# A change to a kernel

A Trainium2 kernel in raw Bass. Each change is traced through the code before it is run; then its result is given, and at the end why.

## The inputs

From the reference program:

~~~python
D_MODEL = 1024
BATCH = 1
SEQ = 512
DEPTH = 2
HEAD_DIM = 64
EPS = 1e-6
N_BRANCH = 3
CONV_WIDTH = D_MODEL
CONV_KERNEL = 31
RET_HEADS = 4
RET_QK_DIM = D_MODEL // RET_HEADS
RET_V_DIM = 2 * RET_QK_DIM
RET_CHUNK = 128
RET_THETA = 10000.0
ATTN_HEADS = D_MODEL // HEAD_DIM
ATTN_KV_HEADS = 4
ATTN_WINDOW = 128
ATTN_BLOCK = 128
ROPE_THETA = 500000.0
ROPE_DIM = HEAD_DIM // 4
IN_SPLITS = (
    2 * CONV_WIDTH,
    CONV_WIDTH,
    RET_HEADS * RET_QK_DIM,
    RET_HEADS * RET_QK_DIM,
    RET_HEADS * RET_V_DIM,
    RET_HEADS * RET_V_DIM,
    ATTN_HEADS * HEAD_DIM,
    ATTN_KV_HEADS * HEAD_DIM,
    ATTN_KV_HEADS * HEAD_DIM,
    ATTN_HEADS * HEAD_DIM,
    N_BRANCH * D_MODEL,
)
IN_WIDTH = sum(IN_SPLITS)
DEPTH_2 = 1
CHUNK = 64
GM_BLOCK = 128
GM_GROUP_DIM = 128
GM_WIDTH = D_MODEL
GM_GROUPS = GM_WIDTH // GM_GROUP_DIM
HG_DK = 128
HG_DV = 128
HG_HEADS = D_MODEL // 128
HG_KWIDTH = HG_HEADS * HG_DK
HG_WIDTH = HG_HEADS * HG_DV
HG_CHUNK = 16
def setup_inputs(seed=0):
    out = dict(first_inputs(seed))
    for name, value in second_inputs(seed + 1).items():
        if name != "x":
            out[name + "_2"] = value
    return out
def setup_inputs(seed=0):
    import zlib
    import numpy as np
    out = dict(_drawn_inputs(seed))
    spreads = {}
    factors = {'conv_b': 3.066,
     'conv_ln_g': 5.144,
     'conv_ln_b': 5.909,
     'q_norm_g': 8.0,
     'k_norm_g': 8.0,
     'attn_sink': 8.0}
    for name, (base, spread) in spreads.items():
        noise = np.random.default_rng([zlib.crc32(name.encode()), seed]).standard_normal(out[name].shape)
        drawn = base * np.exp(spread * noise) if base else spread * noise
        out[name] = __import__('jax').numpy.asarray(drawn.astype(out[name].dtype))
    for name, factor in factors.items():
        out[name] = (out[name] * factor).astype(out[name].dtype)
    return out
~~~

## The kernel

This version passes the check below. Parts that the changes do not touch are left out, as marked.

~~~python
import concourse.bass as bass
from concourse import mybir
from contextlib import ExitStack
P = 128
T = 512
PRIMED = 1
D = 1024
NT = D // P
DEPTH = 2
TAPS = 31
# ... lines 11 to 16 stand in the diff
SEGMENTS = (16, 32, 64, 128)
FF = 2816
FF_GROUPS = (8, 8, 6)
ALPHA = 2.0 ** 0.25
RMS_EPS = 1e-6
LN_EPS = 1e-5
LAYER_GROUPS = 39
LAYER_USES = 43
GLU, QKV0, RET, RET3, ATT, ATT_OUT, CONV_GATE, CONV_OUT, RET_GATE, W_OUT = (
    (0, 0), (4, 4), (6, 6), (18, 21), (21, 25), (25, 29), (29, 33), (31, 35), (35, 39), (37, 41))
BLOCK_G = DEPTH * LAYER_GROUPS
BLOCK_U = DEPTH * LAYER_USES
HG, GM_V, HG_OUT, GM_U, GM_OUT, MIX_OUT, PLE = (0, 8, 10, 14, 16, 20, 22)
N_SLABS = 4 * BLOCK_G + 4 * 22 + 2 + 8 + 2 * 22 + 8 * 3
C_NORM, C_CB, C_CG, C_CLB = 0, 8, 16, 24
C_DW = 32
C_BG = C_DW + 8 * TAPS
C_QG, C_KG = C_BG + 24, C_BG + 25
# ... lines 35 to 37 left out
B_LN0, B_IN, B_GM, B_LB, B_OG, B_LN1, B_LN2, B_PLE = 0, 16, 80, 96, 112, 120, 136, 152
NVEC2 = 160
U_SIZE = 14208
U_A, U_B, U_C, U_VT, U_SG, U_T, U_VF, U_DT = 0, 2048, 4096, 6144, 8192, 10240, 12288, 13312
def build(nc, ins, out, xsave):
    f32, f32r, i16, i32 = mybir.dt.float32, mybir.dt.float32r, mybir.dt.int16, mybir.dt.int32
    A = mybir.ActivationFunctionType
    O = mybir.AluOpType
    AX = mybir.AxisListType.X
    ctx = ExitStack()
    with ctx:
        def sb(name, shape, dt=f32):
            return ctx.enter_context(nc.sbuf_tensor(name, shape, dt))
        raw = sb("raw", [P, 2, NT * P])
# ... lines 52 to 57 left out
        cv = sb("cv", [P, NT, VW])
        yr = sb("yr", [P, NT, T])
        tab = sb("tab", [P, 2, T])
        amask = sb("amask", [P, 3 * P])
        ident = sb("ident", [P, P])
        ones = sb("ones", [P, P])
        blk64 = sb("blk64", [P, P])
        rot = sb("rot", [P, P])
        vec = sb("vec", [P, NVEC])
        vec2 = sb("vec2", [P, NVEC2])
# ... lines 68 to 70 left out
        U = sb("U", [P, U_SIZE])
        gem = ctx.enter_context(nc.psum_tensor("gem", [P, 4, T], f32))
        xp = ctx.enter_context(nc.psum_tensor("xp", [P, 4, T], f32))
# ... lines 74 to 85 left out
        QK, OT, ST, SG, TT, VF = (tiles(U_A, 4), tiles(U_B, 4), tiles(U_C, 4), tiles(U_SG, 4),
                                  tiles(U_T, 4), tiles(U_VF, 2))
        VT = tiles(U_VT, 4)
        DT = U[:, U_DT:U_DT + 896]
        RS = U[:, U_DT:U_DT + T]
# ... lines 91 to 94 left out
        NORMED = [KA[:, 0, :], KA[:, 1, :]] + QR
# ... lines 96 to 99 left out
        PTA, PTB, PTC = U[:, U_C + 2 * T:U_C + 3 * T], U[:, U_C + 3 * T:U_C + 3 * T + 3 * P], \
            U[:, U_VT + 2 * T:U_VT + 2 * T + 3 * P]
# ... lines 102 to 107 stand in the diff
        KES, QDS = (dict(zip(SEGMENTS, [first] + [U[:, n * T:(n + 1) * T] for n in rest]))
                    for first, rest in ((KE, (14, 16, 18)), (QD, (15, 17, 19))))
        SS = tiles(20 * T, 3, P)
# ... lines 111 to 115 left out
        VG = XC = tiles(0, 8)
# ... lines 117 to 119 left out
        GB = U[:, U_T + 1024:U_T + 2048].rearrange("p (a b) -> p a b", a=NT)
        VNT = tiles(U_VF, 2)
        GW2 = tiles(U_SG + 1024, 2)
        NEGLG, NSK, DW = sm[:, 0:8], sm[:, 8:24], sm[:, 24:56]
        EPS, EPS5, ONE = sm[:, 56:57], sm[:, 57:58], sm[:, 58:59]
        MX, NM, RSUM, ES, DEN, REC = (sm[:, c:c + 4] for c in (59, 63, 67, 71, 75, 79))
        LB, OML, NBF, LBT = lbs[:, 0:8], lbs[:, 8:16], lbs[:, 16:24], lbs[:, 24:40]
        def sem(name):
            return ctx.enter_context(nc.semaphore(name))
        raw_in = [sem(f"raw_in{i}") for i in range(2)]
# ... lines 130 to 139 stand in the diff
        vt_done, vt_ready, score_done, st_ready = (sem(n) for n in ("vt_done", "vt_ready", "score_done", "st_ready"))
        pv_done, o_ready, conv_done = sem("pv_done"), sem("o_ready"), sem("conv_done")
        osum, omean, ocent, osq, ossq, ovar, orstd = (sem(n) for n in (
# ... lines 143 to 157 left out
        vn_ready, vn_t, vnt_ready, gm_done, gm_read = (sem(n) for n in (
            "vn_ready", "vn_t", "vnt_ready", "gm_done", "gm_read"))
        sg_used = sem("sg_used")
        block = ctx.enter_context(nc.Block())
        def apart(eng):
            eng.sem_inc(passed, 1)
# ... lines 164 to 171 stand in the diff
                    sp.dma_start(raw[:, s, :], W[g * 2 + s]).then_inc(raw_in[s], 16)
            for i in range(NT):
# ... lines 174 to 180 stand in the diff
            pool.memset(EPS, RMS_EPS).then_inc(consts, 1)
            pool.memset(EPS5, LN_EPS).then_inc(consts, 1)
            pool.memset(ONE, 1.0).then_inc(consts, 1)
            pool.memset(cv[:, :, 0:PAD], 0.0).then_inc(consts, 1)
            pool.memset(cv[:, :, PAD + T:VW], 0.0).then_inc(consts, 1)
            def low(G, k):
                pool.wait_ge(hi_done, G * 4 + (k + 1))
                for h in range(2):
                    c = slice(h * NT * P // 2, (h + 1) * NT * P // 2)
                    part = pool.tensor_tensor(wlo[:, k % 4, c], raw[:, k % 2, c], whi[:, k % 4, c].bitcast(f32),
# ... lines 191 to 195 left out
            for k in range(N_SLABS % 4):
                low(N_SLABS // 4, k)
# ... lines 198 to 204 stand in the diff
                pe.wait_ge(lo_done, G * 4 + (k + 1))
                for bank, uses, terms in outs:
                    pe.wait_ge(evac[bank], uses + PRIMED)
                    for n, (r, hi, lo) in enumerate(terms):
# ... lines 209 to 215 left out
                        mm = pe.matmul(o, wl, hi, start=False, stop=(n == len(terms) - 1))
# ... lines 217 to 221 left out
            def zslab(G, k, uses, first=None, n=NT, k0=0):
                full(G, k, uses, zhi, zlo, n, first, k0)
            def abreast(G, ks, uses, first, k0=0):
# ... lines 225 to 227 left out
                for r in range(NT):
                    pe.wait_ge(h_ready, first + (r + 1))
                    for k in ks:
# ... lines 231 to 234 left out
                        mm = pe.matmul(o, wl, hhi[:, r, :], start=False, stop=(r == NT - 1))
                        if r == NT - 1:
                            mm.then_inc(slab_done, 1)
# ... lines 238 to 249 stand in the diff
                    for k in range(4):
                        hslab(g0 + (it + GLU[0]), k, u0 + (it + GLU[1]))
# ... lines 252 to 446 left out
                def branch_out(G, u, first=None):
                    hslab(G, 0, u)
                    zslab(G, 1, u, first)
                    hslab(G, 2, u)
                    zslab(G, 3, u)
# ... lines 452 to 465 left out
                with pe.Fori(0, 4) as it:
                    branch_out(g0 + (it + CONV_OUT[0]), u0 + (it + CONV_OUT[1]), (z_ready, L * 40 + 24 + PRIMED))
# ... lines 468 to 491 stand in the diff
            def head_products(p, G, u):
                def rows(a, b):
                    for n in range(a, b):
# ... lines 495 to 501 left out
                        mm = pe.matmul(gem[:, k, :], wl, hhi[:, r, :], start=False, stop=(r == NT - 1))
# ... lines 503 to 550 left out
            Go, uo = BLOCK_G + HG_OUT, BLOCK_U + HG_OUT
            def branch_out(G, u, first=None):
                hslab(G, 0, u)
                zslab(G, 1, u, first)
                hslab(G, 2, u)
# ... lines 556 to 566 stand in the diff
                    pe.wait_ge(gm_read, i - 1)
                for tb in range(4):
                    mm = pe.matmul(xp[:, 2 + i % 2, tb * P:(tb + 1) * P], VNT[:, i % 2, tb * P:(tb + 1) * P],
                                   GW[:, i, :], start=True, stop=True)
                mm.then_inc(gm_done, 1)
            for i in range(NT):
                hslab(BLOCK_G + GM_U, i, BLOCK_U + GM_U)
                pe.wait_ge(vn_ready, i + 1)
                for tb in range(4):
                    mm = pe.transpose(xp[:, i % 2, tb * P:(tb + 1) * P], VG[:, i, tb * P:(tb + 1) * P], ident[:, :])
                mm.then_inc(vn_t, 1)
                if i:
                    spatial(i - 1)
# ... lines 580 to 595 stand in the diff
            m0, z0 = 0, Z0 + 24
            for n in FF_GROUPS:
                with pe.Fori(0, n // 2) as it:
# ... lines 599 to 621 stand in the diff
                    act.wait_ge(slab_done, G * 4 + (k - 3) + PRIMED)
                act.activation(whi[:, k % 4, :], raw[:, k % 2, :], A.Copy).then_inc(hi_done, 1)
            def tick(G, k):
                high(G, k + 3)
                act.wait_ge(slab_done, G * 4 + (k + 1) + PRIMED)
            def read(k, dst, func, bias=0.0, scale=1.0, bank=None):
                b = k % 4 if bank is None else bank
                act.activation(dst, gem[:, b, :], func, bias=bias, scale=scale).then_inc(evac[b], 1)
            def log_exp():
                act.preload_act_table_set("natural_log_exp_and_others")
            def inv_sqrt(dst, src, n, eps, count):
# ... lines 633 to 655 stand in the diff
                        tick(g0 + (it + GLU[0]), k)
                        if k % 2 == 0:
                            act.wait_ge(evac[k + 1], u0 + (it + GLU[1]) + PRIMED)
                            read(k, SG[:, k // 2, :], A.Sigmoid)
# ... lines 660 to 666 stand in the diff
                    act.activation(VT[:, :, v * P:(v + 1) * P],
                                   xp[:, 2 + v % 2, :].rearrange("p (a b) -> p a b", a=4), A.Copy)\
# ... lines 669 to 679 left out
                def o_read(hd, v):
                    act.wait_ge(pv_done, L * 16 + hd * 4 + (v + 1))
                    act.activation(OT[:, v, :], xp[:, v % 2, :], A.Copy).then_inc(o_ready, 1)
                def gates(G, hd):
                    act.wait_ge(dt_arg, L * 4 + hd + 1)
# ... lines 685 to 697 stand in the diff
                    for v in range(4):
                        act.wait_ge(ocent, L * 16 + hd * 4 + (v + 1))
                        act.activation(ST[:, v, :], OT[:, v, :], A.Square).then_inc(osq, 1)
# ... lines 701 to 768 left out
                for s in range(18):
# ... lines 770 to 773 left out
                    if s < 16:
                        exps(s)
# ... lines 776 to 782 stand in the diff
                        for k in range(4):
                            tick(G, k)
# ... lines 785 to 797 left out
                with act.Fori(0, 2) as it:
                    for k in range(4):
# ... lines 800 to 804 left out
                        act.activation(TT[:, 2 + k % 2, :], TT[:, k % 2, :], A.Silu,
                                       bias=vec[:, bass.ds(i + C_CLB, 1)], scale=vec[:, bass.ds(i + C_CG, 1)])\
# ... lines 807 to 811 left out
                with act.Fori(0, 2) as it:
                    for k in range(4):
# ... lines 814 to 844 stand in the diff
                read(0, F2, A.Sigmoid, bias=nbf, scale=-1.0)
                log_exp()
                act.wait_ge(f_ready, hd + 1)
                act.activation(BC, F1, A.Ln).then_inc(lf_ready, 1)
# ... lines 849 to 862 left out
            def el_g(G, hd):
                tick(G, 3)
                dst = cv[:, hd, 0:T]
# ... lines 866 to 872 stand in the diff
            el_g(G, 0)
            def head_turned(p):
# ... lines 875 to 910 left out
            def gates2(G, u, base):
                for k in range(4):
                    tick(G, k)
                    if k % 2 == 0:
                        act.wait_ge(evac[k + 1], u + PRIMED)
                        read(k, SGB[:, k // 2, :], A.Sigmoid, bias=base(k // 2))
            G, u = BLOCK_G + HG_OUT, BLOCK_U + HG_OUT
# ... lines 918 to 929 stand in the diff
                read(i, cv[:, i, 0:T], A.Gelu_apprx_tanh, bias=col(B_IN, i))
                act.wait_ge(vn_t, i + 1)
                act.activation(VNT[:, i % 2, :], xp[:, i % 2, :], A.Copy).then_inc(vnt_ready, 1)
# ... lines 933 to 935 left out
            act.wait_ge(evac[3], u + PRIMED)
            with act.Fori(0, 4) as it:
# ... lines 938 to 953 stand in the diff
                act.wait_ge(sg_used, max(k - 2 - 3, 0) + PRIMED)
                read(k, SGB[:, k % 4, :], A.Sigmoid, bias=col(B_PLE, k - 2))
            m0 = 0
            act.preload_act_table(A.Silu)
            for g, n in enumerate(FF_GROUPS):
# ... lines 959 to 967 left out
                if g < 2:
                    with act.Fori(0, 2) as it:
# ... lines 970 to 979 stand in the diff
            dve.sem_inc(z_ready, 1)
            dve.sem_inc(ke_ready, 1)
            dve.sem_inc(qd_ready, 1)
# ... lines 983 to 986 left out
            def split(hi, lo, src, count):
# ... lines 988 to 999 stand in the diff
                    dve.drain()
# ... lines 1001 to 1078 left out
                def center(hd):
                    dve.wait_ge(omean, L * 4 + hd + 1)
                    for v in range(4):
                        stt(OT[:, v, :], xp[:, 0, :], -1.0 / T, OT[:, v, :], O.mult, O.add).then_inc(ocent, 1)
# ... lines 1083 to 1138 left out
                def square(n):
                    dve.drain()
                    if n >= 2:
                        dve.wait_ge(evac[(n - 2) % 4], u + ((n - 2) // 4 + 1) + PRIMED)
                    tt(RT[0], NORMED[n], NORMED[n], O.mult).then_inc(a_sq, 1)
# ... lines 1144 to 1262 left out
                with dve.Fori(0, 2) as it:
                    for k in range(4):
# ... lines 1265 to 1267 left out
                        dve.drain()
                        tt(TT[:, k % 2, :], MG[:, i, :], TT[:, k % 2, :], O.add)
# ... lines 1270 to 1311 stand in the diff
            dve.reciprocal(OML, OML)
            dve.drain()
# ... lines 1314 to 1322 left out
            def el_f(hd):
                dve.wait_ge(evac[0], BU + 1 + hd + PRIMED)
                ts(F1, F1, lcol(OML, hd), lcol(LB, hd), O.mult, O.add).then_inc(f_ready, 1)
# ... lines 1326 to 1413 left out
            def merge(G, u, tile, first):
                for k in (1, 3):
                    product(G, k)
                    dve.wait_ge(evac[k - 1], u + 1 + PRIMED)
                    m = MG2[:, tile(k // 2), :]
                    if first:
                        tt(m, gem[:, k, :], SGB[:, k // 2, :], O.mult).then_inc(evac[k], 1)
                    else:
                        tt(TT[:, k // 2, :], gem[:, k, :], SGB[:, k // 2, :], O.mult).then_inc(evac[k], 1)
                        dve.drain()
# ... lines 1424 to 1437 stand in the diff
                tt(TT[:, 0, :].rearrange("p (a b) -> p a b", a=4), xp[:, 2 + i % 2, :].rearrange("p (a b) -> p a b", a=4),
                   GB[:, i:i + 1, :].to_broadcast([P, 4, P]), O.add).then_inc(gm_read, 1)
# ... lines 1440 to 1447 left out
            for i in range(NT):
                split(zhi[:, i, :], zlo[:, i, :], MG2[:, i, :], z_ready)
# ... lines 1450 to 1465 stand in the diff
                dve.wait_ge(evac[k % 4], up + 3 + (k - 2) // 4 + PRIMED)
                tt(TT[:, k % 2, :], SGB[:, k % 4, :], PL[:, i, :], O.mult).then_inc(sg_used, 1)
# ... lines 1468 to 1470 left out
            m0, z0 = 0, 0
            for n in FF_GROUPS:
                with dve.Fori(0, n // 2) as it:
                    G, u = Gp + (it + (2 + m0 // 4)), up + (it + (4 + m0 // 4))
                    for k in (3, 5):
# ... lines 1476 to 1478 left out
                        tt(TT[:, j, :], gem[:, k % 4, :], SGB[:, j, :], O.mult).then_inc(evac[k % 4], 1)
                        dve.drain()
# ... lines 1481 to 1496 stand in the diff
def kernel(**inputs):
    import numpy as np
# ... lines 1499 to 1582 left out
    vecs = np.stack([np.concatenate([
        cols(a["norm_g"][l]), cols(a["conv_b"][l]), cols(a["conv_ln_g"][l]), cols(a["conv_ln_b"][l]),
        a["conv_dw"][l].reshape(TAPS, NT, P).transpose(2, 1, 0).reshape(P, -1),
        cols(a["b_gate"][l]), cols(np.tile(a["q_norm_g"][l], 2)), cols(np.tile(a["k_norm_g"][l], 2)),
        spread(a["attn_sink"][l]), spread(a["ret_decay"][l])], 1) for l in range(DEPTH)])
    vec2 = np.concatenate([cols(a[n]) for n in (
        "ln0_g_2", "ln0_b_2", "b_in_2", "gm_norm_g_2", "gm_norm_b_2", "hg_lb_logits_2", "hg_norm_g_2",
        "ln1_g_2", "ln1_b_2", "ln2_g_2", "ln2_b_2", "b_ple_gate_2")], 1)
# ... lines 1591 to 1605 left out
    part, col = np.arange(P)[:, None], np.arange(P)[None, :]
# ... lines 1607 to 1610 left out
    tab_hg = np.zeros((P, 2, T), f)
# ... lines 1612 to 1628 left out
    ins = {k: nc.dram_tensor(f"in_{k}", v.shape, mybir.dt.from_np(v.dtype), kind="ExternalInput").ap()
           for k, v in arrays.items()}
    out = nc.dram_tensor("out_y", (NT, P, T), mybir.dt.float32, kind="ExternalOutput").ap()
    xsave = nc.dram_tensor("xsave", (DEPTH + 1, P, NT, T), mybir.dt.float32, kind="Internal").ap()
# ... lines 1633 to 1635 left out
~~~

## The check

Each version is built for the chip and then run in the instruction-level simulator with its race detector on. The run must end, and the outputs must be finite and agree with the reference within bounds. A version can fail by a data race, a semaphore race, a deadlock, NaN or inf, wrong values, a read of memory that it has not written, or a refusal by the build. The simulator fills memory that was never written with NaN and refuses most reads of bytes that still belong to an earlier tile. The race detector takes semaphore waits and drains, with what follows from them, as order. Queue order serves between TensorE's matmuls and transposes, except in the row-tile case below; on another engine it does not order a compute instruction's write after an earlier compute instruction's read, whatever the distance. It also counts as data races, when nothing orders them, two engines on one PSUM bank and 32-partition quadrant, reads included; two matmuls from different row tiles of one tiling mode into one bank and quadrant; and two Pool instructions in which different Q7 cores both read or both write the same 16 partitions, the cores being counted from each operand's start partition. A wait on an engine's compute instruction covers its earlier compute instructions. Most reads of SBUF or PSUM bytes last written under another tensor's name are refused, padding included.

## Change 1, to the kernel above

~~~diff
--- before.py
+++ after.py
@@ -11,6 +11,7 @@
 PAD = TAPS // 2
 EARLY, EARLY_GLU, EARLY_PIECE = 4, 8, 12
 HEAD_CUT = 27
+LN_TURNS = ((), (), (), (), (), (0, 1, 2, 3), (4,), (5, 6, 7))
 VW = T + 2 * PAD
 HEADS = 4
 CHUNK16 = 16
@@ -102,6 +103,7 @@
         PTS = {0: PTA[:, 0:2 * P], 3: PTA[:, 2 * P:4 * P], 1: PTB, 2: PTC}
         ZT = [U[:, U_VT + 3 * T:U_VT + 4 * T], U[:, U_VF + T:U_VF + 2 * T]]
         MG, XN = tiles(U_A, 8), tiles(U_C, 8)
+        DSQ, VAR = U[:, U_VF:U_VF + T], U[:, U_VF + T:U_VF + 2 * T]
         F1, F2, BC, EB, ENB, E3, QS, KD = (U[:, n * T:(n + 1) * T] for n in range(8))
         KE, QD, VFH, SMK = (U[:, n * T:(n + 1) * T] for n in (8, 9, 10, 13))
         KT, VTK = tiles(11 * T, 4, P), tiles(12 * T, 4, P)
@@ -130,10 +132,12 @@
         hi_done, lo_done, slab_done = sem("hi_done"), sem("lo_done"), sem("slab_done")
         evac = [sem(f"evac{b}") for b in range(4)]
         const_in, x_in, x_out, tab_in, vec_in = (sem(n) for n in ("const_in", "x_in", "x_out", "tab_in", "vec_in"))
+        x_first = [sem(f"x_first{i}") for i in range(4)]
         gm_in, gb_in, p_in, out_done = (sem(n) for n in ("gm_in", "gb_in", "p_in", "out_done"))
         consts, passed = sem("consts"), sem("passed")
-        sq_ready, sq_used, rstd = sem("sq_ready"), sem("sq_used"), sem("rstd")
-        ln_mean, ln_cent, pre_ready = sem("ln_mean"), sem("ln_cent"), sem("pre_ready")
+        sq_ready, sq_added, sq_sum, ssq, rstd = (sem(n) for n in ("sq_ready", "sq_added", "sq_sum", "ssq", "rstd"))
+        ln_part, ln_mean, ln_cent, ln_rest, ln_off, ln_dsq, ln_var, ln_mul, ln_out = (sem(n) for n in (
+            "ln_part", "ln_mean", "ln_cent", "ln_rest", "ln_off", "ln_dsq", "ln_var", "ln_mul", "ln_out"))
         h_ready, z_ready = sem("h_ready"), sem("z_ready")
         layer_done, out_ready = sem("layer_done"), sem("out_ready")
         lg_ready, dt_arg, dt_ready, roped = sem("lg_ready"), sem("dt_arg"), sem("dt_ready"), sem("roped")
@@ -164,8 +168,10 @@
         @block.sync
         def _(sp):
             W = ins["slabs"]
-            for s in range(2):
-                sp.dma_start(raw[:, s, :], W[s]).then_inc(raw_in[s], 16)
+            sp.dma_start(raw[:, 0, :], W[0]).then_inc(raw_in[0], 16)
+            for i in range(4):
+                sp.dma_start(XN[:, 2 * i:2 * i + 2, :], ins["x"][:, 2 * i:2 * i + 2, :]).then_inc(x_first[i], 16)
+            sp.dma_start(raw[:, 1, :], W[1]).then_inc(raw_in[1], 16)
             with sp.Fori(1, N_SLABS // 2) as g:
                 for s in range(2):
                     sp.wait_ge(lo_done, g * 2 + (s - 1))
@@ -174,7 +180,7 @@
                 sp.wait_ge(out_ready, i + 1)
                 sp.dma_start(out[i], yr[:, i, :]).then_inc(out_done, 16)
             sp.wait_ge(out_done, 16 * NT)
-            sp.wait_ge(x_out, 16 * (DEPTH + 1))
+            sp.wait_ge(x_out, 16 * (DEPTH - 1))
         @block.gpsimd
         def _(pool):
             pool.memset(ones[:, :], 1.0).then_inc(consts, 1)
@@ -198,7 +204,6 @@
         @block.tensor
         def _(pe):
             pe.sem_inc(slab_done, 1)
-            pe.sem_inc(sq_used, 1)
             pe.wait_ge(consts, 1)
             pe.wait_ge(const_in, 16 * 6)
             def gemm(G, k, outs, first=None):
@@ -238,12 +243,23 @@
             def half(G, k, uses, first=None):
                 gemm(G, k, [((2 * k + j) % 4, uses + (2 * k + j) // 4,
                              [(4 * j + r, zhi[:, r, :], zlo[:, r, :]) for r in range(4)]) for j in range(2)], first)
+            def square_sum(n, bank):
+                pe.wait_ge(sq_sum, n + 1)
+                pe.matmul(xp[:, bank, :], ones[:, :], TT[:, 2, :], start=True, stop=False)
+                pe.wait_ge(sq_ready, 8 * n + 8)
+                pe.matmul(xp[:, bank, :], ones[:, :], TT[:, 1, :], start=False, stop=True).then_inc(ssq, 1)
+            def mean_sum(n):
+                pe.wait_ge(ln_part, n + 1)
+                pe.matmul(xp[:, 0, :], ones[:, :], TT[:, 3, :], start=True, stop=True).then_inc(ln_mean, 1)
+            def shifted_sums(n, last):
+                pe.wait_ge(ln_rest, (0, None, 1, 2)[n] + 1)
+                pe.matmul(xp[:, 1, :], ones[:, :], TT[:, 3, :], start=True, stop=False)
+                pe.wait_ge(ln_cent, 8 * n + 8)
+                pe.matmul(xp[:, 1, :], ones[:, :], last, start=False, stop=True).then_inc(ln_off, 1)
+                square_sum(DEPTH + n, 2)
             def layer(L):
                 g0, u0 = L * LAYER_GROUPS, L * LAYER_USES
-                for i in range(NT):
-                    pe.wait_ge(sq_ready, L * 8 + (i + 1))
-                    pe.matmul(xp[:, 0, :], ones[:, :], TT[:, i % 2, :], start=(i == 0),
-                              stop=(i == NT - 1)).then_inc(sq_used, 1)
+                square_sum(L, 0)
                 abreast(g0 + GLU[0], range(3), u0 + GLU[1], L * 8)
                 hslab(g0 + GLU[0], 3, u0 + GLU[1])
                 with pe.Fori(1, 4) as it:
@@ -468,24 +484,14 @@
                 with pe.Fori(0, 2) as it:
                     for k in range(4):
                         hslab(g0 + (it + RET_GATE[0]), k, u0 + (it + RET_GATE[1]))
-                with pe.Fori(0, 2) as it:
-                    for k in range(4):
-                        zslab(g0 + (it + W_OUT[0]), k, u0 + (it + W_OUT[1]), (z_ready, L * 40 + 32 + PRIMED) if k == 0 else None)
-            with pe.Fori(0, DEPTH) as L:
+                for i in range(NT):
+                    zslab(g0 + W_OUT[0] + i // 4, i % 4, u0 + W_OUT[1] + i // 4,
+                          (z_ready, L * 40 + 32 + PRIMED) if i == 0 else None)
+                    if L == DEPTH - 1 and i == 4:
+                        mean_sum(0)
+            for L in range(DEPTH):
                 layer(L)
-            def ln_stats(n, src, ready):
-                for i in range(NT):
-                    ready(i)
-                    mm = pe.matmul(xp[:, 0, :], ones[:, :], src(i), start=(i == 0), stop=(i == NT - 1))
-                mm.then_inc(ln_mean, 1)
-            def ln_squares(n):
-                for i in range(NT):
-                    pe.wait_ge(sq_ready, 8 * (DEPTH + n) + i + 1)
-                    pe.matmul(xp[:, 1, :], ones[:, :], TT[:, i % 2, :], start=(i == 0),
-                              stop=(i == NT - 1)).then_inc(sq_used, 1)
-            pe.wait_ge(layer_done, DEPTH + PRIMED)
-            ln_stats(0, lambda i: XN[:, i, :], lambda i: None)
-            ln_squares(0)
+            shifted_sums(0, XN[:, 7, :])
             G, u = BLOCK_G + HG, BLOCK_U + HG
             abreast(G, range(3), u, 8 * DEPTH)
             hslab(G, 3, u)
@@ -556,11 +562,11 @@
                 zslab(G, 3, u)
             Z0 = DEPTH * 40
             branch_out(Go, uo, (z_ready, Z0 + PRIMED))
-            ln_stats(1, lambda i: VG[:, i, :], lambda i: None)
+            mean_sum(1)
             branch_out(Go + 1, uo + 1)
-            ln_squares(1)
-            with pe.Fori(2, 4) as it:
-                branch_out(Go + it, uo + it)
+            branch_out(Go + 2, uo + 2)
+            square_sum(DEPTH + 1, 2)
+            branch_out(Go + 3, uo + 3)
             def spatial(i):
                 pe.wait_ge(vnt_ready, i + 1)
                 if i >= 2:
@@ -580,16 +586,17 @@
             spatial(7)
             with pe.Fori(0, 4) as it:
                 branch_out(BLOCK_G + (it + GM_OUT), BLOCK_U + (it + GM_OUT), (z_ready, Z0 + 8 + PRIMED))
-            with pe.Fori(0, 2) as it:
-                for k in range(4):
-                    zslab(BLOCK_G + (it + MIX_OUT), k, BLOCK_U + (it + MIX_OUT),
-                          (z_ready, Z0 + 16 + PRIMED) if k == 0 else None)
+            for i in range(NT):
+                zslab(BLOCK_G + MIX_OUT + i // 4, i % 4, BLOCK_U + MIX_OUT + i // 4,
+                      (z_ready, Z0 + 16 + PRIMED) if i == 0 else None)
+                if i == 4:
+                    mean_sum(2)
             Gp, up = BLOCK_G + PLE, BLOCK_U + PLE
             for k in range(2):
                 gemm(Gp, k, [(j, up + k, [(2 * j + r, hhi[:, 6 + r, :], hlo[:, 6 + r, :]) for r in range(2)])
                              for j in range(4)], (h_ready, 8 * DEPTH + 8))
-            ln_stats(2, lambda i: XC[:, i, :], lambda i: pe.wait_ge(pre_ready, i + 1))
-            ln_squares(2)
+                if k == 0:
+                    shifted_sums(2, XC[:, 7, :])
             abreast(Gp, range(2, 5), up + 2, 8 * DEPTH + 10, k0=2)
             for k in range(5, 10):
                 hslab(Gp, k, up + 2, k0=2)
@@ -599,23 +606,24 @@
                     for k in range(2, 6):
                         hslab(Gp + (it + (2 + m0 // 4)), k, up + (it + (4 + m0 // 4)), k0=2)
                 m0 += 2 * n
-                with pe.Fori(0, 2) as it:
-                    for k in range(2, 6):
-                        zslab(Gp + (it + (2 + m0 // 4)), k, up + (it + (4 + m0 // 4)),
-                              (z_ready, z0 + PRIMED) if k == 2 else None, n, k0=2)
+                for i in range(NT):
+                    zslab(Gp + (2 + m0 // 4) + i // 4, 2 + i % 4, up + (4 + m0 // 4) + i // 4,
+                          (z_ready, z0 + PRIMED) if i == 0 else None, n, k0=2)
+                    if z0 + n == Z0 + 24 + sum(FF_GROUPS) and i == 4:
+                        mean_sum(3)
                 m0, z0 = m0 + 8, z0 + n
-            ln_stats(3, lambda i: cv[:, i, 0:T], lambda i: pe.wait_ge(pre_ready, 8 + i + 1))
-            ln_squares(3)
+            shifted_sums(3, cv[:, 7, 0:T])
         @block.scalar
         def _(act):
             for b in range(4):
                 act.sem_inc(evac[b], 1)
             act.sem_inc(vt_ready, 1)
             act.sem_inc(hg_rstd, 1)
-            act.dma_start(XN, ins["x"]).then_inc(x_in, 16)
             for n, (dst, name) in enumerate(((ident, "ident"), (blk64, "blk64"), (rot, "rot"), (amask, "amask"),
                                              (dist, "dist"), (vec2, "vec2"))):
                 act.dma_start(dst[:, :], ins[name]).then_inc(const_in, 16)
+            act.dma_start(vec[:, :], ins["vecs"][0]).then_inc(vec_in, 16)
+            act.dma_start(tab[:, :, :], ins["tab_ret"]).then_inc(tab_in, 16)
             def high(G, k, free=True):
                 act.wait_ge(raw_in[k % 2], G * 32 + 16 * (k // 2 + 1))
                 if free:
@@ -633,23 +641,38 @@
                 act.activation(dst, src, A.Ln, bias=eps, scale=1.0 / n)
                 act.drain()
                 act.activation(dst, dst, A.Exp, scale=-0.5).then_inc(count, 1)
-            for k in range(3):
-                high(0, k, False)
-            act.dma_start(xsave[0], ins["x"]).then_inc(x_out, 16)
+            def square(n, i, src):
+                if i >= 3:
+                    act.wait_ge(sq_added, 5 * n + (i - 2))
+                act.activation(TT[:, i % 2 if i else 2, :], src, A.Square).then_inc(sq_ready, 1)
+            def norm_root(n, eps):
+                act.wait_ge(ssq, n + 1)
+                inv_sqrt(RS, xp[:, 0 if n < DEPTH else 2, :], D, eps, rstd)
+            def shifted_root(n):
+                act.wait_ge(ln_off, (0, None, 1, 2)[n] + 1)
+                act.activation(DSQ, xp[:, 1, :], A.Square, scale=1.0 / D).then_inc(ln_dsq, 1)
+                act.wait_ge(ln_var, (0, None, 1, 2)[n] + 1)
+                inv_sqrt(RS, VAR, 1.0, EPS5, rstd)
+            def centered(n, i, src):
+                act.wait_ge(ln_cent, 8 * n + i + 1)
+                square(DEPTH + n, i, src)
+            def affine(n, i, src, gcol, count=None):
+                act.wait_ge(ln_mul, (0, None, 8, 16)[n] + i + 1)
+                act.activation(yr[:, i, :], src, A.Identity, bias=vec2[:, gcol + NT + i:gcol + NT + i + 1],
+                               scale=vec2[:, gcol + i:gcol + i + 1]).then_inc(ln_out if count is None else count, 1)
+            log_exp()
+            high(0, 0, False)
+            for i in range(NT):
+                if i % 2 == 0:
+                    act.wait_ge(x_first[i // 2], 16)
+                square(0, i, XN[:, i, :])
+                if i == 3:
+                    high(0, 1, False)
+            high(0, 2, False)
             def layer(L):
                 g0, u0 = L * LAYER_GROUPS, L * LAYER_USES
-                act.wait_ge(layer_done, L + PRIMED)
-                act.dma_start(vec[:, :], ins["vecs"][L]).then_inc(vec_in, 16)
-                act.dma_start(tab[:, :, :], ins["tab_ret"]).then_inc(tab_in, 16)
-                log_exp()
-                act.wait_ge(x_in, L * 16 + 16)
                 act.wait_ge(consts, 6)
-                for i in range(NT):
-                    if i >= 2:
-                        act.wait_ge(sq_used, L * 8 + (i - 1) + PRIMED)
-                    act.activation(TT[:, i % 2, :], XN[:, i, :], A.Square).then_inc(sq_ready, 1)
-                act.wait_ge(sq_used, L * 8 + 8 + PRIMED)
-                inv_sqrt(RS, xp[:, 0, :], D, EPS, rstd)
+                norm_root(L, EPS)
                 act.preload_act_table(A.Sigmoid)
                 with act.Fori(0, 4) as it:
                     for k in range(4):
@@ -660,7 +683,8 @@
                 log_exp()
                 act.wait_ge(vec_in, L * 16 + 16)
                 act.activation(NEGLG, vec[:, C_RD:C_RD + 8], A.Exp).then_inc(lg_ready, 1)
-                act.wait_ge(x_out, L * 16 + 16)
+                if L:
+                    act.wait_ge(x_out, L * 16)
                 def turned(hd, v):
                     n = L * 18 + hd * 4 + (v + 1)
                     act.wait_ge(vt_done, n)
@@ -685,13 +709,13 @@
                     act.activation(DT, DT, A.Exp).then_inc(dt_ready, 1)
                     act.preload_act_table(A.Silu)
                     for k in range(4):
+                        if k == 3:
+                            o_read(hd, 0)
+                            o_read(hd, 1)
                         tick(G, k)
                         act.wait_ge(z_ready, L * 40 + hd * 4 + PRIMED)
                         read(k, SG[:, k, :], A.Silu)
-                        if k == 3:
-                            log_exp()
-                            o_read(hd, 0)
-                            o_read(hd, 1)
+                    log_exp()
                     o_read(hd, 2)
                     o_read(hd, 3)
                 def squares(hd):
@@ -776,7 +800,7 @@
                     if s < 2:
                         a_inv(8 + s)
                 act.wait_ge(z_ready, L * 40 + 24 + PRIMED)
-                act.dma_start(XN, xsave[L]).then_inc(x_in, 16)
+                act.dma_start(XN, xsave[L] if L else ins["x"]).then_inc(x_in, 16)
                 def gate_ticks(ph, base):
                     with act.Fori(0, 4) as it:
                         G, u = g0 + (it + ph[0]), u0 + (it + ph[1])
@@ -814,31 +838,41 @@
                         tick(g0 + (it + RET_GATE[0]), k)
                         act.wait_ge(z_ready, L * 40 + 32 + it * 4 + PRIMED)
                         read(k, SG[:, k, :], A.Sigmoid, bias=vec[:, bass.ds(it * 4 + (C_BG + 8 + k), 1)])
-                with act.Fori(0, 2) as it:
-                    for k in range(4):
-                        high(g0 + (it + W_OUT[0]), k + 3)
-                act.wait_ge(layer_done, L + 1 + PRIMED)
-                act.dma_start(xsave[L + 1], XN).then_inc(x_out, 16)
-            with act.Fori(0, DEPTH) as L:
+                if L < DEPTH - 1:
+                    act.dma_start(vec[:, :], ins["vecs"][L + 1]).then_inc(vec_in, 16)
+                    act.dma_start(tab[:, :, :], ins["tab_ret"]).then_inc(tab_in, 16)
+                else:
+                    act.dma_start(tab[:, :, :], ins["tab_hg"]).then_inc(tab_in, 16)
+                log_exp()
+                for i in range(NT):
+                    high(g0 + W_OUT[0] + i // 4, i % 4 + 3)
+                    if L < DEPTH - 1:
+                        act.wait_ge(evac[i % 4], u0 + W_OUT[1] + i // 4 + 1 + PRIMED)
+                        square(L + 1, i, XN[:, i, :])
+                    else:
+                        for j in LN_TURNS[i]:
+                            centered(0, j, XN[:, j, :])
+                if L < DEPTH - 1:
+                    act.wait_ge(layer_done, L + 1 + PRIMED)
+                    act.dma_start(xsave[L + 1], XN).then_inc(x_out, 16)
+            for L in range(DEPTH):
                 layer(L)
-            act.dma_start(tab[:, :, :], ins["tab_hg"]).then_inc(tab_in, 16)
             def col(c, i):
                 return vec2[:, c + i:c + i + 1] if isinstance(i, int) else vec2[:, bass.ds(i + c, 1)]
-            def ln_squares(n, src):
-                log_exp()
-                for i in range(NT):
-                    act.wait_ge(ln_cent, 8 * n + i + 1)
-                    act.wait_ge(sq_used, 8 * (DEPTH + n) + (i - 1) + PRIMED)
-                    act.activation(TT[:, i % 2, :], src(i), A.Square).then_inc(sq_ready, 1)
-                act.wait_ge(sq_used, 8 * (DEPTH + n) + 8 + PRIMED)
-                inv_sqrt(RS, xp[:, 1, :], D, EPS5, rstd)
-            ln_squares(0, lambda i: XN[:, i, :])
+            shifted_root(0)
+            for i in range(NT):
+                affine(0, i, XN[:, i, :], B_LN0)
+                if i == 1:
+                    high(BLOCK_G + HG, 3)
             act.wait_ge(lb_arg, 1)
             act.activation(LBT, LBT, A.Exp).then_inc(lb_exp, 1)
             f_n = B_IN + 24
-            def el_f(G, hd):
+            def el_f(G, hd, first=False):
                 act.preload_act_table(A.Sigmoid)
-                tick(G, 0)
+                if first:
+                    act.wait_ge(slab_done, G * 4 + 1 + PRIMED)
+                else:
+                    tick(G, 0)
                 act.wait_ge(ke_ready, hd * 2 + PRIMED)
                 act.activation(F1, gem[:, 0, :], A.Sigmoid, bias=col(f_n, hd))
                 nbf = NBF[:, hd:hd + 1] if isinstance(hd, int) else NBF[:, bass.ds(hd, 1)]
@@ -866,7 +900,7 @@
                 read(3, dst, A.Silu, bias=col(B_IN + 40, hd))
             act.wait_ge(lb_ready, 1)
             G = BLOCK_G + HG
-            el_f(G, 0)
+            el_f(G, 0, True)
             el_i(G, 0)
             el_exp(0)
             el_q(G, 0)
@@ -918,12 +952,15 @@
             hb = B_IN + 56
             gates2(G, u, lambda r: col(hb, r))
             act.dma_start(GW, ins["gm_w"]).then_inc(gm_in, 16)
+            for i in range(NT):
+                centered(1, i, VG[:, i, :])
             gates2(G + 1, u + 1, lambda r: col(hb, 2 + r))
-            ln_squares(1, lambda i: VG[:, i, :])
+            act.dma_start(GB, ins["gm_b"]).then_inc(gb_in, 16)
+            gates2(G + 2, u + 2, lambda r: col(hb, 4 + r))
+            log_exp()
+            norm_root(DEPTH + 1, EPS5)
             act.preload_act_table(A.Sigmoid)
-            act.dma_start(GB, ins["gm_b"]).then_inc(gb_in, 16)
-            with act.Fori(2, 4) as it:
-                gates2(G + it, u + it, lambda r: col(hb, it * 2 + r))
+            gates2(G + 3, u + 3, lambda r: col(hb, 6 + r))
             act.preload_act_table(A.Gelu_apprx_tanh)
             for i in range(NT):
                 tick(BLOCK_G + GM_U, i)
@@ -938,16 +975,23 @@
                 gates2(BLOCK_G + (it + GM_OUT), BLOCK_U + (it + GM_OUT), lambda r: col(B_IN + 48, it * 2 + r))
             act.wait_ge(z_ready, DEPTH * 40 + 16 + PRIMED)
             act.dma_start(GW2, ins["p"]).then_inc(p_in, 16)
-            with act.Fori(0, 2) as it:
-                for k in range(4):
-                    high(BLOCK_G + (it + MIX_OUT), k + 3)
+            log_exp()
+            for i in range(NT):
+                high(BLOCK_G + MIX_OUT + i // 4, i % 4 + 3)
+                for j in LN_TURNS[i]:
+                    centered(2, j, XC[:, j, :])
             Gp, up = BLOCK_G + PLE, BLOCK_U + PLE
             act.wait_ge(z_ready, DEPTH * 40 + 24 + PRIMED)
-            for k in range(2):
-                tick(Gp, k)
-                for j in range(4):
-                    read(j, PL[:, k * 4 + j, :], A.Copy)
-            ln_squares(2, lambda i: XC[:, i, :])
+            tick(Gp, 0)
+            for j in range(4):
+                read(j, PL[:, j, :], A.Copy)
+            shifted_root(2)
+            for i in range(NT):
+                if i == 2:
+                    tick(Gp, 1)
+                    for j in (2, 3, 0, 1):
+                        read(j, PL[:, 4 + j, :], A.Copy)
+                affine(2, i, XC[:, i, :], B_LN1)
             act.preload_act_table(A.Sigmoid)
             for k in range(2, 10):
                 tick(Gp, k)
@@ -970,10 +1014,16 @@
                         for k in range(2, 6):
                             high(Gp + (it + (2 + m0 // 4)), k + 3)
                 else:
-                    for k in range(2, 7):
-                        high(Gp + (2 + m0 // 4), k + 3)
+                    log_exp()
+                    for i in range(NT):
+                        if i < 5:
+                            high(Gp + (2 + m0 // 4), i + 5)
+                        for j in LN_TURNS[i]:
+                            centered(3, j, cv[:, j, 0:T])
                 m0 += 8
-            ln_squares(3, lambda i: cv[:, i, 0:T])
+            shifted_root(3)
+            for i in range(NT):
+                affine(3, i, cv[:, i, 0:T], B_LN2, out_ready)
         @block.vector
         def _(dve):
             tt, ts, stt = dve.tensor_tensor, dve.tensor_scalar, dve.scalar_tensor_tensor
@@ -988,12 +1038,76 @@
                 dve.tensor_copy(hi, src)
                 dve.drain()
                 tt(lo, src, hi.bitcast(f32), O.subtract).then_inc(count, 1)
+            def add_square(n, i):
+                dve.drain()
+                dve.wait_ge(sq_ready, 8 * n + i + 1)
+                tt(TT[:, 2, :], TT[:, 2, :], TT[:, i % 2, :], O.add).then_inc(sq_added if i < 6 else sq_sum, 1)
+            def ln_tiles(n, src, make):
+                def center(i):
+                    stt(src(i), xp[:, 0, :], -2.0 / D, src(i), O.mult, O.add).then_inc(ln_cent, 1)
+                for i in range(4):
+                    make(i)
+                    dve.drain()
+                    if i == 1:
+                        tt(TT[:, 3, :], src(0), src(1), O.add)
+                    elif i > 1:
+                        last = tt(TT[:, 3, :], TT[:, 3, :], src(i), O.add)
+                last.then_inc(ln_part, 1)
+                make(4)
+                dve.wait_ge(ln_mean, n + 1)
+                dve.drain()
+                for i in range(5):
+                    center(i)
+                for i in (1, 2, 3):
+                    add_square(DEPTH + n, i)
+                make(5)
+                dve.drain()
+                center(5)
+                dve.drain()
+                tt(TT[:, 3, :], src(4), src(5), O.add)
+                add_square(DEPTH + n, 4)
+                make(6)
+                dve.drain()
+                center(6)
+                dve.drain()
+                tt(TT[:, 3, :], TT[:, 3, :], src(6), O.add).then_inc(ln_rest, 1)
+                add_square(DEPTH + n, 5)
+                add_square(DEPTH + n, 6)
+                make(7)
+                dve.drain()
+                center(7)
+                dve.drain()
+            def ln_shifted(n, src, each=None):
+                def shift(i):
+                    stt(src(i), xp[:, 1, :], -1.0 / D, src(i), O.mult, O.add)
+                m = (0, None, 1, 2)[n]
+                dve.wait_ge(ln_off, m + 1)
+                shift(0)
+                dve.wait_ge(ln_dsq, m + 1)
+                dve.wait_ge(ssq, DEPTH + n + 1)
+                stt(VAR, xp[:, 2, :], 1.0 / D, DSQ, O.mult, O.subtract).then_inc(ln_var, 1)
+                shift(1)
+                shift(2)
+                shift(3)
+                dve.drain()
+                dve.wait_ge(rstd, DEPTH + n + 1)
+                for i in range(NT + 1):
+                    if i < NT:
+                        tt(src(i), src(i), RS, O.mult).then_inc(ln_mul, 1)
+                    if i < 4:
+                        shift(4 + i)
+                    if each and i:
+                        dve.wait_ge(ln_out, (0, None, 8)[n] + i)
+                        each(i - 1)
+                    elif i < 4:
+                        dve.drain()
+            for i in range(1, 7):
+                add_square(0, i)
             def layer(L):
                 g0, u0 = L * LAYER_GROUPS, L * LAYER_USES
                 def product(G, k):
                     dve.wait_ge(slab_done, G * 4 + (k + 1) + PRIMED)
                 dve.wait_ge(vec_in, L * 16 + 16)
-                dve.wait_ge(x_in, L * 16 + 16)
                 dve.wait_ge(rstd, L + 1)
                 for i in range(NT):
                     stt(TT[:, i % 2, :], XN[:, i, :], vec[:, C_NORM + i:C_NORM + i + 1], RS, O.mult, O.mult)
@@ -1270,42 +1384,34 @@
                         dve.drain()
                         split(zhi[:, i, :], zlo[:, i, :], TT[:, k % 2, :], z_ready)
                         dve.drain()
-                dve.wait_ge(x_in, L * 16 + 32)
-                apart(dve)
-                with dve.Fori(0, 2) as it:
-                    for k in range(4):
-                        i = it * 4 + k
-                        product(g0 + (it + W_OUT[0]), k)
-                        tt(XN[:, i, :], gem[:, k, :], XN[:, i, :], O.add).then_inc(evac[k], 1)
-                dve.drain().then_inc(layer_done, 1)
-            with dve.Fori(0, DEPTH) as L:
+                dve.wait_ge(x_in, L * 16 + 16)
+                def residual(i):
+                    product(g0 + W_OUT[0] + i // 4, i % 4)
+                    tt(XN[:, i, :], gem[:, i % 4, :], XN[:, i, :], O.add).then_inc(evac[i % 4], 1)
+                if L < DEPTH - 1:
+                    for i in range(NT):
+                        residual(i)
+                        if i >= 2:
+                            add_square(L + 1, i - 1)
+                    dve.drain().then_inc(layer_done, 1)
+                else:
+                    ln_tiles(0, lambda i: XN[:, i, :], residual)
+            for L in range(DEPTH):
                 layer(L)
             def col(c, i):
                 return vec2[:, c + i:c + i + 1] if isinstance(i, int) else vec2[:, bass.ds(i + c, 1)]
             def product(G, k):
                 dve.wait_ge(slab_done, G * 4 + (k + 1) + PRIMED)
-            def ln_center(n, src):
-                dve.wait_ge(ln_mean, n + 1)
-                for i in range(NT):
-                    stt(src(i), xp[:, 0, :], -1.0 / D, src(i), O.mult, O.add).then_inc(ln_cent, 1)
-            def ln_scale(n, src, dst, gcol, each):
-                dve.wait_ge(rstd, DEPTH + n + 1)
-                for i in range(NT):
-                    tt(src(i), src(i), RS, O.mult)
-                    dve.drain()
-                    each(i, ts(dst(i), src(i), col(gcol, i), col(gcol + NT, i), O.mult, O.add))
             l0, l1 = vec2[:, B_LB:B_LB + 8], vec2[:, B_LB + 8:B_LB + 16]
             tt(LB, l0, l1, O.max)
             dve.drain()
             tt(LBT[:, 0:8], l0, LB, O.subtract)
             tt(LBT[:, 8:16], l1, LB, O.subtract).then_inc(lb_arg, 1)
             ts(NBF, vec2[:, B_IN + 24:B_IN + 32], -1.0, None, O.mult)
-            dve.wait_ge(x_out, 16 * (DEPTH + 1))
-            ln_center(0, lambda i: XN[:, i, :])
-            def h_split(i, ins_):
+            def h_split(i):
                 dve.drain()
                 split(hhi[:, i, :], hlo[:, i, :], yr[:, i, :], h_ready)
-            ln_scale(0, lambda i: XN[:, i, :], lambda i: yr[:, i, :], B_LN0, h_split)
+            ln_shifted(0, lambda i: XN[:, i, :], h_split)
             dve.wait_ge(lb_exp, 1)
             tt(OML, LBT[:, 0:8], LBT[:, 8:16], O.add)
             dve.drain()
@@ -1424,14 +1530,30 @@
                         tt(m, m, TT[:, k // 2, :], O.add)
                         dve.drain()
             G, u = BLOCK_G + HG_OUT, BLOCK_U + HG_OUT
+            for i in range(4):
+                dve.wait_ge(evac[i], BLOCK_U + GM_V + 2 + PRIMED)
+            tt(TT[:, 3, :], VG[:, 0, :], VG[:, 1, :], O.add)
+            for i in range(2, NT):
+                dve.drain()
+                last = tt(TT[:, 3, :], TT[:, 3, :], VG[:, i, :], O.add)
+            last.then_inc(ln_part, 1)
             merge(G, u, lambda r: r, True)
-            ln_center(1, lambda i: VG[:, i, :])
+            dve.wait_ge(ln_mean, 2)
+            for i in range(NT):
+                stt(VG[:, i, :], xp[:, 0, :], -1.0 / D, VG[:, i, :], O.mult, O.add).then_inc(ln_cent, 1)
+            for i in range(1, 7):
+                add_square(DEPTH + 1, i)
             merge(G + 1, u + 1, lambda r: 2 + r, True)
-            with dve.Fori(2, 4) as it:
-                merge(G + it, u + it, lambda r: it * 2 + r, True)
+            merge(G + 2, u + 2, lambda r: 4 + r, True)
+            merge(G + 3, u + 3, lambda r: 6 + r, True)
             dve.wait_ge(gm_in, 16)
             dve.memset(GW[64:P, :, 0:64], 0.0)
-            ln_scale(1, lambda i: VG[:, i, :], lambda i: VG[:, i, :], B_GM, lambda i, x: x.then_inc(vn_ready, 1))
+            dve.wait_ge(rstd, DEPTH + 2)
+            for i in range(NT):
+                v = VG[:, i, :]
+                tt(v, v, RS, O.mult)
+                dve.drain()
+                ts(v, v, col(B_GM, i), col(B_GM + NT, i), O.mult, O.add).then_inc(vn_ready, 1)
             dve.wait_ge(gb_in, 16)
             for i in range(NT):
                 dve.wait_ge(gm_done, i + 1)
@@ -1450,16 +1572,16 @@
             dve.wait_ge(p_in, 16)
             for i in range(2):
                 split(hhi[:, 6 + i, :], hlo[:, 6 + i, :], GW2[:, i, :], h_ready)
-            with dve.Fori(0, 2) as it:
-                for k in range(4):
-                    i = it * 4 + k
-                    product(BLOCK_G + (it + MIX_OUT), k)
-                    stt(XC[:, i, :], yr[:, i, :], ALPHA, gem[:, k, :], O.mult, O.add).then_inc(evac[k], 1)
-            dve.drain().then_inc(pre_ready, 8)
-            ln_center(2, lambda i: XC[:, i, :])
+            def mixed(i):
+                product(BLOCK_G + MIX_OUT + i // 4, i % 4)
+                stt(XC[:, i, :], yr[:, i, :], ALPHA, gem[:, i % 4, :], O.mult, O.add).then_inc(evac[i % 4], 1)
+            ln_tiles(2, lambda i: XC[:, i, :], mixed)
             Gp, up = BLOCK_G + PLE, BLOCK_U + PLE
-            product(Gp, 1)
-            ln_scale(2, lambda i: XC[:, i, :], lambda i: yr[:, i, :], B_LN1, h_split)
+            def h_last(i):
+                if i == 6:
+                    product(Gp, 1)
+                h_split(i)
+            ln_shifted(2, lambda i: XC[:, i, :], h_last)
             dve.drain()
             for k in range(2, 10):
                 i = k - 2
@@ -1481,16 +1603,19 @@
                         split(zhi[:, it * 2 + j, :], zlo[:, it * 2 + j, :], TT[:, j, :], z_ready)
                         dve.drain()
                 m0 += 2 * n
-                with dve.Fori(0, 2) as it:
-                    for k in range(2, 6):
-                        product(Gp + (it + (2 + m0 // 4)), k)
-                        y = cv[:, it * 4 + (k - 2), 0:T]
-                        tt(y, gem[:, k % 4, :], y, O.add).then_inc(evac[k % 4], 1)
-                dve.drain()
+                def added(i):
+                    k = 2 + i % 4
+                    product(Gp + (2 + m0 // 4) + i // 4, k)
+                    y = cv[:, i, 0:T]
+                    tt(y, gem[:, k % 4, :], y, O.add).then_inc(evac[k % 4], 1)
+                if m0 + 8 < 2 * sum(FF_GROUPS) + 24:
+                    for i in range(NT):
+                        added(i)
+                    dve.drain()
+                else:
+                    ln_tiles(3, lambda i: cv[:, i, 0:T], added)
                 m0 += 8
-            dve.drain().then_inc(pre_ready, 8)
-            ln_center(3, lambda i: cv[:, i, 0:T])
-            ln_scale(3, lambda i: cv[:, i, 0:T], lambda i: yr[:, i, :], B_LN2, lambda i, x: x.then_inc(out_ready, 1))
+            ln_shifted(3, lambda i: cv[:, i, 0:T])
 def _matmul_layout(m, cols=None):
     k, n = m.shape
     return m.reshape(k // P, P, n // P, P).transpose(2, 1, 0, 3)
~~~

### Trace

1. Hunks in order.
 - Constants: `LN_TURNS`; views `DSQ, VAR` at U_VF.
 - Semaphores: `x_first[0..3]`, `sq_added`, `sq_sum`, `ssq`, `ln_*`; `sq_used` and `pre_ready` go.
 - sync: x arrives in four pieces under `x_first`; the final `x_out` target becomes 16*(DEPTH-1).
 - TensorE: `square_sum`, `mean_sum`, `shifted_sums` on xp banks 0, 1, 2, reading TT[1], TT[2], TT[3]; the W_OUT, MIX_OUT and last FF loops are unrolled, with `mean_sum` at i == 4.
 - ScalarE start: vec and tab loads move to the front; new `square`, `norm_root`, `shifted_root`, `centered`, `affine`.
 - ScalarE layer: `o_read` moves before `tick(G, 3)`; the next vec and tab loads move to the layer end.
 - ScalarE second block: squares of LN 1 move after gates2(G), and the GB load moves after gates2(G+1).
 - VectorE: `add_square`, `ln_tiles`, `ln_shifted`; LN 1 is written out with an early TT[3] sum and its squares added in TT[2].

2. Do the counts of the square pipeline agree? ScalarE writes `TT[:, i % 2 if i else 2, :]`, so square 0 goes to TT[2], 1 to TT[1], 2 to TT[0], 3 to TT[1], 7 to TT[1]. For i >= 3 it waits for `sq_added` at 5n + (i - 2). VectorE adds i = 1..6; i = 1..5 raise `sq_added` (5 per n) and i = 6 raises `sq_sum`. For n = 0, i = 3 waits for 1 (square 1 added, TT[1] free), i = 4 waits for 2, and i = 7 waits for 5 (square 5 added). PE takes TT[2] after `sq_sum` n+1 and TT[1] after `sq_ready` 8n+8. The counts agree, and both writers of TT[2] are ordered by `sq_ready` and the drain.

3. Do the x counts agree? `x_in` is raised only by the reload in each layer, so L*16+16 is 16 and then 32. `x_out` is raised once, at L = 0; layer 1 waits for 16 before U is reused, and sync waits for 16 at the end. Layer 1 reloads from xsave[1], which that wait covers. Layer 0 reloads from the input. These close.

4. Is a mean in bank 0 scaled correctly? `ln_tiles` puts tiles 0..3 in TT[3], 512 of the 1024 features, and subtracts 2/D times that sum, a half mean. The rest is corrected through `shifted_sums`: the centred tiles 0..3 sum to zero, TT[3] holds 4+5+6, and the last tile is added by the second matmul, giving the total offset; `shift` uses -1/D. The variance is the mean square minus `DSQ`. The arithmetic holds, and reading the PSUM offset with one PSUM input per instruction is legal.

5. Now the layer end: `act.dma_start(vec[:, :], ins["vecs"][L + 1])` comes straight after the RET_GATE loop, whose last trip is `read(k, SG[:, k, :], A.Sigmoid, bias=vec[...])`. The removed lines put `act.wait_ge(layer_done, L + PRIMED)` before the vec load, which followed from VectorE products that had waited for those reads. In the new order, for it = 1, k = 3, the wait before the read is `z_ready` L*40+36, which does not cover that read itself, and nothing stands between the read and the DMA trigger. The Trainium skill's PSUM page says the sequencer waits only for earlier instructions to be dispatched, not completed. The bias read and the DMA write of vec are therefore without a printed order. The check says queue order on such an engine does not order a compute instruction's write after an earlier compute instruction's read. This is a strong suspicion of a race; whether the detector treats a DMA trigger on ScalarE's queue like any other write is the only point open.

6. LN 1 buffers next. `GB = U[:, U_T + 1024:U_T + 2048]` spans columns 11264 to 12288. `TT` is `tiles(U_T, 4)` with U_T = 10240 and T = 512 columns a tile (2048 columns up to U_VF = 12288), so TT[2] is 11264..11776 and TT[3] is 11776..12288. GB lies exactly on TT[2] and TT[3]. The question is whether the GB load waits until both sums have been consumed.

7. ScalarE's order is: gates2(G); the GW load; `centered(1, i, ...)` for i = 0..7; gates2(G + 1); `act.dma_start(GB, ins["gm_b"])`; gates2(G + 2); `norm_root(DEPTH + 1, EPS5)`; gates2(G + 3). The last square waits for `sq_added` 5*3+5 = 20, which says squares 1..5 have been added.
 The tick for k = 3 in gates2(G+1) waits for slab_done of slab 3 of G+1. Inside gates2, the evac wait at k = 2 is for bank 3 at u+1+PRIMED, the state after merge(G).

8. TT[3]: PE runs `mean_sum(1)` before branch_out(Go+1), whose slab_done ScalarE has seen, so the mean read is complete and GB does not hurt it.

9. TT[2]: VectorE finishes the running sum with `add_square(DEPTH+1, 6)`, raising `sq_sum`, before merge(G+1). PE reads it in `square_sum(DEPTH + 1, 2)`, which is issued after `branch_out(Go + 2, uo + 2)`. Its lines are `pe.wait_ge(sq_sum, n + 1)` and a matmul with moving operand `TT[:, 2, :]`. The signal of that read is `ssq`, and ScalarE waits for `ssq` only in `norm_root`, which comes after the GB load. Slab_done of G+1 comes before the PE read in PE's program. Hence no chain leads from the TT[2] matmul to the GB load.

10. Can some other line delay the load or protect TT[2]? The load has no wait of its own; its neighbours are the Sigmoid reads of gates2(G+1). The `gb_in` wait is on VectorE much later and orders only the addition of GB. The removed sequence put the load behind `ln_squares(1)`, with its waits on `sq_used`, and the squares then used only TT[0] and TT[1]. Neither protection remains. Even the VectorE write of `add_square(DEPTH+1, 6)` is not covered by any wait of ScalarE before the load. So the load of gm_b writes TT[2] while the sum may still be read; with Go+2 still to run, the DMA will likely land first, and the variance is then formed from gm_b. The detector sees a DMA write and a TensorE read of one region without an order.

11. Remaining places, briefly. `VAR`/`DSQ` at U_VF are written and read through `ln_dsq`, `ln_var`, `rstd`. `affine` waits for `ln_mul` at 0, 8, 16 plus i + 1, matching eight per use; `h_split` waits for `ln_out` at 0 and 8 plus i. PLE reads 2, 3, 0, 1 touch separate evac semaphores. No further certain fault appears there.

12. Weighing: the LN 1 overlap of GB and TT[2] is unordered on every schedule, and the vec reload in layer 0 is a likely earlier case of the same class. Wrong values could follow from the first, but the detector reports the unordered access itself. The forecast is a data race.

Verdict before the run: it fails with a data race (chance of passing: 4 in 100).

### Result

The version failed with a data race.

~~~text
RaceCondition: Single-core race (core 0)
WRITE(vec) without proper synchronization with prior op READ(vec) which is Activation instruction #496, but this WRITE is only synchronized with Activation instructions through #495. The current op is SDMA packets on HWDGE queue of Activation (qActDynamicHW) engines 0,1,2,3,4,5,6,7,8,9,10,11,12,13,14,15 (#10 on engine 0).
Prior Instruction I-10962 : ACT Activation out=[dt.float32@U_set+8704:[[14208, 128], [1, 512]]] in=[dt.float32@gem_set+512:[[2048, 128], [1, 512]], dt.float32@vec_set:R[Activation_tmp_10960][[330, 128], [1, 1]], 1, 0] func=ActivationFunctionType.Sigmoid  update:S[evac1]++1
Current Instruction I-10995 : ACT DMACopy out=[dt.float32@vec_set:[[330, 128], [1, 330]]] in=[dt.float32@in_vecs_set+42240:[[330, 128], [1, 330]]] queue=qActDynamicHW mode=Copy oob_is_err=True cce_op=AluOpType.bypass single_packet=False ant_dge_precooked=True  update:S[vec_in]+=16
~~~

## Trying a fix

Step 5 found it: write I-10995 (`vec_in`) follows bias read I-10962 (#496, `evac1`, hence k = 1); ordering stops at #495. The k = 3 read's `evac[3]` count covers every such read. Step 10's GB load needs `ssq`; `shift(0)` shares xp bank 1 with the DSQ read, needing `ln_dsq`.

~~~diff
--- before.py
+++ after.py
@@ -840,4 +840,5 @@
                         read(k, SG[:, k, :], A.Sigmoid, bias=vec[:, bass.ds(it * 4 + (C_BG + 8 + k), 1)])
                 if L < DEPTH - 1:
+                    act.wait_ge(evac[3], u0 + W_OUT[1] + PRIMED)
                     act.dma_start(vec[:, :], ins["vecs"][L + 1]).then_inc(vec_in, 16)
                     act.dma_start(tab[:, :, :], ins["tab_ret"]).then_inc(tab_in, 16)
@@ -956,8 +957,8 @@
                 centered(1, i, VG[:, i, :])
             gates2(G + 1, u + 1, lambda r: col(hb, 2 + r))
-            act.dma_start(GB, ins["gm_b"]).then_inc(gb_in, 16)
             gates2(G + 2, u + 2, lambda r: col(hb, 4 + r))
             log_exp()
             norm_root(DEPTH + 1, EPS5)
+            act.dma_start(GB, ins["gm_b"]).then_inc(gb_in, 16)
             act.preload_act_table(A.Sigmoid)
             gates2(G + 3, u + 3, lambda r: col(hb, 6 + r))
@@ -1083,6 +1084,6 @@
                 m = (0, None, 1, 2)[n]
                 dve.wait_ge(ln_off, m + 1)
+                dve.wait_ge(ln_dsq, m + 1)
                 shift(0)
-                dve.wait_ge(ln_dsq, m + 1)
                 dve.wait_ge(ssq, DEPTH + n + 1)
                 stt(VAR, xp[:, 2, :], 1.0 / D, DSQ, O.mult, O.subtract).then_inc(ln_var, 1)
~~~

RET_GATE uses banks at 39 and 40, so `u0 + W_OUT[1] + PRIMED` (41 + 1) counts the last read of bank 3 and cannot deadlock. `norm_root` waits for `ssq`, after TensorE has read TT[2] and TT[3], before GB lands. With `ln_dsq` first, ScalarE and VectorE no longer read xp bank 1 unordered. The remaining risk is a hidden race in overlaps of U that rest on left-out lines; a pass is likelier than not. Chance of passing: 72 in 100.

The patched version passed the check.

The pass confirms that the `evac[3]` wait closes the reported race. It does not prove the GB and `shift(0)` hunks, which no run tested alone; the patched version was not run on a chip. The patch cures the fault. The GB load no longer overlaps `gates2(G + 2, ...)`, and `shift(0)` no longer overlaps the `DSQ` square; the early vec load ahead of the `W_OUT` loop stays.

## Why change 1 failed

The deciding rule is the check's, and the message shows it for a DMA's write too: queue order outside TensorE does not order a write after an earlier compute instruction's read. Before the change the vec load followed `layer_done`. A chip is exposed too: by the rule of the PSUM page of the Trainium skill that step 5 cites, the load may replace biases still to be read. No chip run shows it.

The trace in hindsight. The forecast was right. Step 12 rested it first on the GB overlap; step 5 had found the pair the message reports, though it looked at k = 3 while the message names k = 1; the result settles its doubt whether a DMA on ScalarE's queue counts as such a write. Step 5 is false in "`z_ready` L*40+36": with `PRIMED` the count is L*40+37. Step 11 is false in "No further certain fault appears there": after the same `ln_off`, VectorE's `shift(0)` and ScalarE's `DSQ` square both read xp bank 1 unordered; the patched version puts `shift(0)` after `ln_dsq`. The GB fault of steps 6 to 10 was not reported by a run; the patched version loads GB after `norm_root(DEPTH + 1, EPS5)`, hence after `ssq`. Step 10's "likely land first" is a guess.

To carry over. When a DMA reload is moved earlier, look for a wait or a drain that orders it after the last reads of the old contents on every engine, the issuing engine and its bias operands included. When a wait lets two engines start on one PSUM bank, check them as a pair too.
